# A change to a kernel

A Trainium2 kernel in raw Bass. Each change is traced through the code before it is run; then its result is given, and at the end why.

## The inputs

From the reference program:

~~~python
D_MODEL = 1024
BATCH = 1
SEQ = 1024
DEPTH = 1
RWKV_HEADS = 8
RWKV_HEAD_DIM = 64
RWKV_DIM = RWKV_HEADS * RWKV_HEAD_DIM
DECAY_LORA = 64
ICLR_LORA = 64
GATE_LORA = 128
RWKV_GN_EPS = 64e-5
FOX_HEADS = 8
FOX_HEAD_DIM = 64
FOX_DIM = FOX_HEADS * FOX_HEAD_DIM
Q_BLOCK = 128
SSM_HEADS = 16
SSM_HEAD_DIM = 64
SSM_DIM = SSM_HEADS * SSM_HEAD_DIM
SSM_GROUPS = 2
SSM_STATE = 128
CONV_WIDTH = 4
SSD_CHUNK = 128
SSM_CONV_DIM = SSM_DIM + 2 * SSM_GROUPS * SSM_STATE
NORM_EPS = 1e-5
N_BRANCHES = 3
RWKV_COLS = 3 * RWKV_DIM + DECAY_LORA + ICLR_LORA + GATE_LORA
FOX_COLS = 3 * FOX_DIM + FOX_HEADS
SSM_COLS = SSM_DIM + SSM_CONV_DIM + SSM_HEADS
GATE_COLS = N_BRANCHES * D_MODEL
OFF_FOX = RWKV_COLS
OFF_SSM = OFF_FOX + FOX_COLS
OFF_GATE = OFF_SSM + SSM_COLS
IN_COLS = OFF_GATE + GATE_COLS
N_EXPERTS = 32
N_EXPERT_GROUPS = 4
EXPERTS_PER_GROUP = N_EXPERTS // N_EXPERT_GROUPS
TOP_K = 2
D_EXPERT = 512
DISPATCH_BLOCK = 128
DEEPNORM_ALPHA = (2 * DEPTH) ** 0.25
~~~

The reference program's inputs, by name, type and shape:

~~~text
x: float32 [1, 1024, 1024]
w_in: float32 [1, 1024, 8984]
rwkv_mu: float32 [1, 1792]
rwkv_w0: float32 [1, 512]
rwkv_w_up: float32 [1, 64, 512]
rwkv_a0: float32 [1, 512]
rwkv_a_up: float32 [1, 64, 512]
rwkv_g_up: float32 [1, 128, 512]
rwkv_k_k: float32 [1, 512]
rwkv_k_a: float32 [1, 512]
rwkv_r_k: float32 [1, 512]
rwkv_gn_g: float32 [1, 512]
rwkv_gn_b: float32 [1, 512]
fox_f_bias: float32 [1, 8]
ssm_conv_w: float32 [1, 4, 1536]
ssm_conv_b: float32 [1, 1536]
ssm_dt_bias: float32 [1, 16]
ssm_a_log: float32 [1, 16]
ssm_d: float32 [1, 16]
ssm_norm_g: float32 [1, 1024]
gate_bias: float32 [1, 3, 1024]
w_br_rwkv: float32 [1, 512, 1024]
w_br_fox: float32 [1, 512, 1024]
w_br_ssm: float32 [1, 1024, 1024]
w_out: float32 [1, 1024, 1024]
ln1_g: float32 [1, 1024]
ln1_b: float32 [1, 1024]
router_w: float32 [1024, 32]
router_bias: float32 [32]
exp_w_gate: float32 [1, 32, 1024, 512]
exp_w_up: float32 [1, 32, 1024, 512]
exp_w_down: float32 [1, 32, 512, 1024]
ln2_g: float32 [1, 1024]
ln2_b: float32 [1, 1024]
~~~

## The kernel

This version passes the check below. Parts that the changes do not touch are left out, as marked.

~~~python
from contextlib import ExitStack
import numpy as np
import concourse.bass as bass
from concourse import mybir
F32 = mybir.dt.float32
F32R = mybir.dt.float32r
BF16 = mybir.dt.bfloat16
I32 = mybir.dt.int32
U32 = mybir.dt.uint32
ALU = mybir.AluOpType
ACT = mybir.ActivationFunctionType
AX = mybir.AxisListType
P = 128
D = 1024
T = 1024
KD = D // P
NT = T // P
HALF = 512
RH, HD = 8, 64
RT = RH * HD // P
FH = 8
SH, SG, SN = 16, 2, 128
ST = SH * HD // P
NCONV = 12
TAPS = 4
E, EG, EPG = 32, 4, 8
DE = 512
FF = DE // P
OVER = 15
N_BLOCKS = E + OVER
N_LISTED = N_BLOCKS + N_BLOCKS % 2
# ... lines 32 to 37 left out
T_Z, T_XBC = 22, 30
T_GATE = 42
N_TILES = 66
GATES_IN_SI = [3 * KD - 2, 3 * KD - 1]
GATES_IN_RI, GATES_IN_RC, GATE_IN_FA, GATE_IN_RO = [KD + 5, KD + 6], [KD + 7], KD + 4, KD + 3
GATES_AHEAD = [GATE_IN_RO, GATE_IN_FA] + GATES_IN_RI + GATES_IN_RC
# ... lines 44 to 50 stand in the diff
MATS = {}
_at = 0
for _name, _n in (("ident", P), ("ones", P), ("before", P), ("before_or_at", P), ("head_ones", P), ("experts", E),
                  ("group_of", E), ("slot0", N_LISTED), ("row0", 16), ("over_ids", 16),
                  ("reset", T)):
    MATS[_name] = _at
# ... lines 57 to 59 left out
def constant_matrices():
    m = np.zeros((P, N_MATS), np.float32)
    i, j = np.arange(P)[:, None], np.arange(P)[None, :]
    def put(name, what):
        m[:, MATS[name]:MATS[name] + what.shape[1]] = what
    put("ident", (i == j) * 1.0)
    put("ones", np.ones((P, P)))
# ... lines 67 to 77 left out
class Chain:
    def __init__(self, eng, sem, per_round=0):
        self.eng, self.sem, self.n, self.base, self.per_round = eng, sem, 0, 0, per_round
    def round(self, i):
        assert self.n in (0, self.per_round) or self.base is None, (self.n, self.per_round)
        self.base, self.n = i * self.per_round, 0
    def __call__(self, ins):
        self.n += 1
        ins.then_inc(self.sem, 1)
        self.eng.wait_ge(self.sem, self.base + self.n)
    def done(self):
        assert self.n == self.per_round, (self.n, self.per_round)
class Space:
# ... lines 91 to 102 left out
    def sb(self, name, shape, dt=F32):
        return self.ctx.enter_context(self.nc.sbuf_tensor(f"{self.stage}_sb_{name}", shape, dt))
    def ps(self, name, shape, dt=F32):
        return self.ctx.enter_context(self.nc.psum_tensor(f"{self.stage}_ps_{name}", shape, dt))
    def sem(self, name):
        self.sems.append(self.nc.alloc_semaphore(f"{self.stage}_{name}"))
        return self.sems[-1]
    def block(self):
        return self.nc.Block(no_gpsimd_drain=True)
def wait_apart(eng, sem, value, stood):
    eng.wait_ge(sem, value)
    eng.sem_inc(stood, 1)
def col(k, name, i=0):
    return k.cols[:, bass.ds(i + COLS[name], 1)]
def mat(k, name, n=P, at=0):
    m, at = (k.rwkv_mats, at - RWKV_MATS) if MATS[name] >= RWKV_MATS else (k.mats, at)
    return m[:, MATS[name] + at:MATS[name] + at + n]
# ... lines 120 to 126 left out
def project_parts(nc, out, w, x, halves=(0, 1)):
# ... lines 128 to 133 left out
def split(eng, high, low, full, rounded, count, done, stood):
    eng.sem_inc(stood, 1)
    eng.tensor_copy(high, full).then_inc(rounded, 1)
    wait_apart(eng, rounded, count, stood)
    eng.tensor_tensor(low, full, high, ALU.subtract).then_inc(done, 1)
class SplitWeights:
    def __init__(self, s, used, k):
        self.full = s.sb("w", [P, KD, P])
        self.high, self.low = [k.next_high, s.sb("w_high", [P, KD, P], F32R)], [k.next_low, s.sb("w_low", [P, KD, P], F32R)]
        self.loaded, self.rounded, self.ready, self.stood = (s.sem(n) for n in (
# ... lines 144 to 161 left out
class HalvedWeights:
    HK = KD // 2
    def __init__(self, s, used, k):
        self.full = s.sb("w", [P, self.HK, P])
        self.high, self.low = [k.next_high, s.sb("w_high", [P, KD, P], F32R)], [k.next_low, s.sb("w_low", [P, KD, P], F32R)]
        self.loaded, self.rounded, self.ready, self.stood = (s.sem(n) for n in (
# ... lines 168 to 189 left out
class UnitWeights:
    HK = KD // 2
    def __init__(self, s, used, k):
        self.full = s.sb("w", [P, self.HK, P])
        self.high, self.low = ([t[:, b * self.HK:(b + 1) * self.HK, :] for b in range(2)] for t in (k.next_high, k.next_low))
        self.loaded, self.rounded, self.ready, self.stood = (s.sem(n) for n in (
# ... lines 196 to 209 left out
BLK = 32
PER_HEAD = P // BLK
def rwkv_inputs(nc, k):
    with Space(nc, "ri") as s:
# ... lines 214 to 226 left out
        ps_x, ps_t = s.ps("x", [P, 2, HALF]), s.ps("t", [P, 2, HALF])
        (up_loaded, ch_out, tok_out, v_out, pairs_out, lb_in, inv_out) = (s.sem(n) for n in (
            "up_loaded", "ch_out", "tok_out", "v_out", "pairs_out", "lb_in", "inv_out"))
        (projected, lora_w, lora_a, norm_sum, bonus_sum, pairs_done, turned, v_turned) = (s.sem(n) for n in (
            "projected", "lora_w", "lora_a", "norm_sum", "bonus_sum", "pairs_done", "turned", "v_turned"))
# ... lines 232 to 261 left out
        with s.block() as block:
# ... lines 263 to 410 left out
                        last = nc.tensor.transpose(by_chunk(out)[:, c, :], src(c), mat(k, "ident"))
# ... lines 412 to 641 left out
            def _(dve):
# ... lines 643 to 712 left out
                for j in range(BLK - 1):
                    below, cols = BLK - 1 - j, j + 1
                    shape = [P, 2, below, cols]
# ... lines 716 to 726 left out
def rwkv_chunks(nc, k):
    with Space(nc, "rc") as s:
# ... lines 729 to 735 left out
        x, xt = ([k.room[:, 5 + 2 * n + b, :].rearrange("p (h t) -> p h t", h=RH) for b in range(2)] for n in range(2))
# ... lines 737 to 742 left out
        ps_l = [s.ps(f"l{n}", [P, HALF]) for n in range(2)]
# ... lines 744 to 752 left out
        zeroed, stood, s_summed = [s.sem(f"zeroed{b}") for b in range(2)], s.sem("stood"), s.sem("s_summed")
# ... lines 754 to 772 left out
        with s.block() as block:
# ... lines 774 to 805 left out
            def _(pe):
                mm = nc.tensor.matmul
# ... lines 808 to 871 left out
                def through(back, n):
                    c, b, first = back
                    if n == 0:
# ... lines 875 to 877 left out
                        for h in range(RH):
                            cols = slice(h * HD, h * HD + HD)
# ... lines 880 to 976 left out
            def _(act):
                copy = nc.scalar.copy
# ... lines 979 to 1008 left out
                def keep_gate(c):
# ... lines 1010 to 1013 left out
                    nc.scalar.activation(gate, ps_g[:, :, :].rearrange("p a b -> p (a b)"), ACT.Sigmoid,
                                         bias=col(k, "gate_bias", g)).then_inc(gate_kept, 1)
# ... lines 1016 to 1035 left out
def rwkv_merge(nc, k):
    with Space(nc, "ro") as s:
        g_up = [s.sb(f"g_up{b}", [P, P]) for b in range(2)]
        yc, sq, sd = ([s.sb(f"{n}{b}", [P, T]) for b in range(2)] for n in ("yc", "sq", "sd"))
        yn = s.sb("yn", [P, T])
        eps = s.sb("eps", [P, 1])
        high_o, low_o = (s.sb(f"{n}_o", [P, RT, T], F32R) for n in ("high", "low"))
        w_b = s.sb("w_b", [P, RT, P])
        high_b, low_b = ([s.sb(f"{m}_b{b}", [P, RT, P], F32R) for b in range(2)] for m in ("high", "low"))
# ... lines 1045 to 1063 left out
        with s.block() as block:
# ... lines 1065 to 1190 left out
            def _(dve):
                nc.vector.memset(eps[:, :], RWKV_EPS).then_inc(eps_set, 1)
                link = Chain(dve, last)
                def center(i):
                    dve.wait_ge(summed, i + 1)
                    if i >= 2:
                        dve.wait_ge(sq_ready, i - 1)
                    nc.vector.scalar_tensor_tensor(yc[i % 2][:, :], flat(ps_m[0]), -1.0 / HD, k.rwkv_oT[:, i, :],
                                                   ALU.mult, ALU.add).then_inc(centered, 1)
# ... lines 1200 to 1232 left out
DT_AT, SMALL, LOW_AT = 32, 48, 64
def fox_project(nc, k):
    with Space(nc, "fp") as s:
# ... lines 1236 to 1240 left out
        qk_high, qk_low = ([s.sb(f"qk_{n}{b}", [P, T], F32R) for b in range(2)] for n in ("high", "low"))
        c_high, c_low = (s.sb(f"c_{n}", [FH, T], F32R) for n in ("high", "low"))
        raw, ab, ln, sums = (k.room[0:SMALL, 6 + n, :] for n in range(4))
        fs, ds = slice(0, FH), slice(DT_AT, SMALL)
        carry, dt = k.room[0:SMALL, 4, :], ab[ds, :]
        bias, a_exp = s.sb("bias", [SMALL, 1]), s.sb("a_exp", [SMALL, 1])
        last_row = k.room[:, 5, KD * SMALL:KD * SMALL + P]
        qk_d = k.fox_qk.rearrange("n (t two) d s -> n t (two d) s", two=2)
        ps = [s.ps(f"t{b}", [P, 2, HALF]) for b in range(2)]
# ... lines 1250 to 1255 left out
        rounded, v_ready, small_ready, cums_stored, stood = (s.sem(n) for n in (
# ... lines 1257 to 1267 left out
        with s.block() as block:
# ... lines 1269 to 1344 left out
            def _(act):
                def keep_high(n):
                    act.wait_ge(projected, n + 3)
                    act.wait_ge(stored[n % 2], 32 * (n // 2) + 32)
                    nc.scalar.activation(qk_high[n % 2][:, :], ps[n % 2][:, :, :].rearrange("p a b -> p (a b)"), ACT.Copy,
                                         scale=HD ** -0.5 if n < pairs else 1.0).then_inc(copied, 1)
# ... lines 1351 to 1391 left out
                v.tensor_copy(last_row[:, :], mat(k, "ident")[:, P - 1:P].to_broadcast([P, P])).then_inc(row_ready, 1)
# ... lines 1393 to 1433 left out
def fox_attend(nc, k):
    with Space(nc, "fa") as s:
        PAIRS, LONG, QW = NT // 2, NT // 2, 32
# ... lines 1437 to 1445 left out
        ps_t, ps_u = s.ps("t", [P, NT, P]), s.ps("u", [P, LONG, P])
# ... lines 1447 to 1472 left out
        with s.block() as block:
# ... lines 1474 to 1492 left out
            def _(pe):
# ... lines 1494 to 1496 left out
                mm = nc.tensor.matmul
# ... lines 1498 to 1520 left out
                        t = nc.tensor.transpose(ps_u[:, j, :], p_short[:, j * P:(j + 1) * P], mat(k, "ident"))
# ... lines 1522 to 1527 left out
                        t = nc.tensor.transpose(ps_t[:, j, :], p_long[:, j * P:(j + 1) * P], mat(k, "ident"))
# ... lines 1529 to 1532 left out
                        t = nc.tensor.transpose(ps_t[:, j, :], p_long[:, j * P:(j + 1) * P], mat(k, "ident"))
# ... lines 1534 to 1571 left out
                        m = nc.tensor.transpose(ps_t[:, (i % 2) * 4 + t, :], o[:, i, t * P:(t + 1) * P], mat(k, "ident"))
                    m.then_inc(o_turned, 1)
            @block.scalar
            def _(act):
# ... lines 1576 to 1579 left out
                nc.scalar.activation(gate, ps_t[:, :, :].rearrange("p c t -> p (c t)"), ACT.Sigmoid,
                                     bias=col(k, "gate_bias", GATE_IN_FA)).then_inc(gate_kept, 1)
# ... lines 1582 to 1636 left out
                v.tensor_copy(eye[:, :], mat(k, "ident")).then_inc(consts, 1)
                v.tensor_scalar(far[:, :], mat(k, "before"), NEG, None, ALU.mult).then_inc(consts, 1)
# ... lines 1639 to 1679 left out
def ssm_inputs(nc, k):
    with Space(nc, "si") as s:
        spare = k.mixer_oT.rearrange("p a t -> p (a t)")
        raw = spare[:, 2 * T:3 * T + 8]
        acc = [spare[:, b * T:(b + 1) * T] for b in range(2)]
        out = [s.sb(f"out{b}", [P, T]) for b in range(2)]
        ps = [s.ps(f"t{b}", [P, 2, HALF]) for b in range(2)]
        ps_t = s.ps("turn", [P, NT, P])
        projected, copied, convolved, silu_done, kept, turned, turn_copied = (s.sem(n) for n in (
# ... lines 1689 to 1700 left out
        with s.block() as block:
# ... lines 1702 to 1719 left out
                        m = nc.tensor.transpose(ps_t[:, c, :], out[b][:, c * P:(c + 1) * P], mat(k, "ident"))
# ... lines 1721 to 1738 left out
            def _(act):
# ... lines 1740 to 1762 left out
                nc.scalar.activation(out[0][:, :], ps[0][:, :, :].rearrange("p a b -> p (a b)"), ACT.Sigmoid,
                                     bias=col(k, "gate_bias", GATES_IN_SI[0])).then_inc(gate_kept, 1)
# ... lines 1765 to 1787 left out
            def _(dve):
# ... lines 1789 to 1804 left out
                    link(nc.vector.tensor_scalar(a, raw[:, 8:8 + T], tap(t, 3), col(k, "conv_b", t), ALU.mult, ALU.add))
# ... lines 1806 to 1809 left out
                def scale(t):
# ... lines 1811 to 1827 left out
def ssm_mix(nc, k):
    PAIRS, PER = SH // 2, ST // SG
    with Space(nc, "sm") as s:
# ... lines 1831 to 1835 left out
        eps, started = s.sb("eps", [P, 1]), s.sb("started", [P, NT, SH])
# ... lines 1837 to 1855 left out
        with s.block() as block:
# ... lines 1857 to 1887 left out
            def _(pe):
                mm = nc.tensor.matmul
# ... lines 1890 to 1935 left out
                def sums(g):
# ... lines 1937 to 1961 left out
            def _(act):
# ... lines 1963 to 1990 left out
                def root(g):
# ... lines 1992 to 2037 left out
            def _(dve):
# ... lines 2039 to 2082 left out
                    v.scalar_tensor_tensor(y(i), y(i), col(k, "ssm_d", i), flat(ps_y), ALU.mult, ALU.add).then_inc(y_taken, 1)
# ... lines 2084 to 2090 left out
                def norm(g, lo, hi):
                    dve.wait_ge(inv_done, g + 1)
                    dve.wait_ge(squared, PER * (g + 1))
                    for j in range(lo, hi):
                        t = PER * g + j
                        v.scalar_tensor_tensor(y(t), y(t), col(k, "norm_g", t), acc[:, :], ALU.mult, ALU.mult).then_inc(normed, 1)
# ... lines 2097 to 2122 left out
def merge_branch(nc, k, n, made):
    n_c, at, o = RT, n * RT, k.mixer_oT
    with Space(nc, f"mg{n}") as s:
        w_b = s.sb("w_b", [P, RT, P])
        high_b, low_b = ([s.sb(f"{m}_b{b}", [P, RT, P], F32R) for b in range(2)] for m in ("high", "low"))
# ... lines 2128 to 2250 left out
def merge_ssm(nc, k):
    gates = [k.mixer_oT[:, c, :] for c in range(RT)] + [k.ssm[:, ST + c, :] for c in range(NCONV - ST)]
    with Space(nc, "mg2") as s:
        term = [k.ssm_zs, k.ssm_acc]
        banks = [s.ps(f"g{b}", [P, 2, HALF]) for b in range(4)]
        ps = banks[2:] + banks[:2]
        (used, gate_kept, o_rounded, o_ready, termed, summed, before_in) = (s.sem(m) for m in (
            "used", "gate_kept", "o_rounded", "o_ready", "termed", "summed", "before_in"))
        y_gated, y_squared, squares_summed, root_done, inv_done, normed, eps_set = (s.sem(m) for m in (
            "y_gated", "y_squared", "squares_summed", "root_done", "inv_done", "normed", "eps_set"))
        PER = ST // SG
        last, eps = k.ssm[:, ST - 1, :], s.sb("eps", [P, 1])
# ... lines 2263 to 2272 left out
        with s.block() as block:
            @block.sync
            def _(sp):
# ... lines 2276 to 2278 left out
                for i in range(KD):
# ... lines 2280 to 2290 left out
                    sp.dma_start(w.full[:, :, :], k.w_br[i, :, 2 * RT:2 * RT + ST, :]).then_inc(w.loaded, 16)
# ... lines 2292 to 2299 left out
            def _(pe):
                pe.sem_inc(used, 2)
                for t in range(n_own):
                    if t >= 4:
                        pe.wait_ge(gate_kept, t - 3)
                    if t == 3:
                        pe.wait_ge(root_done, 1)
# ... lines 2307 to 2319 left out
                            nc.tensor.matmul(ps[3][:, half, :], mat(k, "ones"), k.ssm_acc[:, at], start=True, stop=False)
                            m = nc.tensor.matmul(ps[3][:, half, :], mat(k, "ones"), k.ssm_zs[:, at], start=False, stop=True)
                        m.then_inc(squares_summed, 1)
                for i in range(KD):
# ... lines 2324 to 2329 left out
                    for half in range(2):
                        q = slice(half * HALF, (half + 1) * HALF)
                        for c in range(ST):
                            if i == 0:
                                pe.wait_ge(o_ready, half * ST + c + 1)
# ... lines 2335 to 2340 left out
            def _(act):
# ... lines 2342 to 2349 left out
                nc.scalar.activation(k.ssm_acc[:, :], flat(ps[3]), ACT.Ln, bias=eps[:, :], scale=1.0 / (PER * P)
                                     ).then_inc(root_done, 1)
                act.wait_ge(root_done, 1)
                nc.scalar.activation(k.ssm_acc[:, :], k.ssm_acc[:, :], ACT.Exp, scale=-0.5).then_inc(inv_done, 1)
                for i in range(n_own):
# ... lines 2355 to 2357 left out
                    if i == n_own - 2:
                        act.wait_ge(half_left, 1)
                        act.wait_ge(normed, PER)
                        for half in range(2):
                            if half == 1:
                                act.wait_ge(used, n_own + 2)
                            for c in range(ST):
                                nc.scalar.copy(k.x_high[:, c, tokens[half]], k.ssm[:, c, tokens[half]]).then_inc(o_rounded, 1)
                act.wait_ge(k.w_out_in[0], 16)
                act.wait_ge(o_ready, 2 * ST)
                nc.scalar.copy(k.first_w_high, k.w_out_raw[0]).then_inc(first_w_rounded, 1)
                act.wait_ge(k.w_out_in[1], 16)
                nc.scalar.copy(k.second_w_high, k.w_out_raw[1]).then_inc(second_w_rounded, 1)
                act.wait_ge(second_w_rounded, 1)
            @block.vector
            def _(dve):
                nc.vector.memset(eps[:, :], NORM_EPS).then_inc(eps_set, 1)
                nc.vector.scalar_tensor_tensor(last, last, col(k, "ssm_d", ST - 1), flat(k.last_y), ALU.mult, ALU.add).then_inc(taken, 1)
# ... lines 2376 to 2382 left out
                for t in range(PER, ST):
                    nc.vector.scalar_tensor_tensor(k.ssm[:, t, :], k.ssm[:, t, :], col(k, "norm_g", t), k.ssm_acc[:, :],
                                                   ALU.mult, ALU.mult).then_inc(normed, 1)
                dve.wait_ge(normed, PER)
                for half in range(2):
                    for c in range(ST):
                        dve.wait_ge(o_rounded, half * ST + c + 1)
                        nc.vector.tensor_tensor(k.x_low[:, c, tokens[half]], k.ssm[:, c, tokens[half]],
                                                k.x_high[:, c, tokens[half]], ALU.subtract).then_inc(o_ready, 1)
                dve.wait_ge(before_in, 16)
                for i in range(KD - 1):
# ... lines 2394 to 2404 left out
                    if i == 2:
                        dve.wait_ge(first_w_rounded, 1)
                        nc.vector.tensor_tensor(k.first_w_low, k.w_out_raw[0], k.first_w_high, ALU.subtract).then_inc(first_w_ready, 1)
# ... lines 2408 to 2410 left out
                for half, ready in ((0, (half_done, 1)), (1, (used, n_own + KD + 2))):
# ... lines 2412 to 2417 left out
                    if half == 0:
                        dve.wait_ge(summed, KD - 1)
                        dve.wait_ge(last_summed, 1)
                        dve.wait_ge(first_rounded, 1)
                        nc.vector.tensor_tensor(k.first_low, k.merged[:, :, 0:P], k.first_high, ALU.subtract).then_inc(first_ready, 1)
                dve.wait_ge(last_summed, 2)
                dve.wait_ge(first_ready, 1)
def layer_norm(nc, dve, link, r, out, ln, mv, stats, sd, halves, stood, aggregated, wait_root):
    v = nc.vector
# ... lines 2427 to 2438 stand in the diff
    idx_of, cand, sel, oh1, oh2 = (t[:, lo:hi, :] for t in (*grids, k.sel, *k.chosen))
    best, first, second, g_one, g_best = (t[:, 0:n_t * EG] for t in rows)
    def first_of_max(values, index, n, width, one_hot, value):
        shape = [P, n, width]
        link(v.tensor_reduce(value, values, AX.X, ALU.max))
        link(tt(one_hot, values, value.unsqueeze(2).to_broadcast(shape), ALU.is_lt))
        link(v.scalar_tensor_tensor(one_hot, one_hot, float(P), index, ALU.mult, ALU.add))
        link(v.tensor_reduce(first[:, 0:n], one_hot, AX.X, ALU.min))
        link(tt(one_hot, index, first[:, 0:n].unsqueeze(2).to_broadcast(shape), ALU.is_equal))
# ... lines 2448 to 2451 left out
    link(tt(sel, k.aff[:, lo:hi, :], bias[:, :].unsqueeze(1).to_broadcast([P, n_t, E]), ALU.add))
    first_of_max(by_group(sel), by_group(idx_of), n_t * EG, EPG, by_group(oh1), best)
    link(v.scalar_tensor_tensor(cand, oh1, NEG, sel, ALU.mult, ALU.add))
    first_of_max(by_group(cand), by_group(idx_of), n_t * EG, EPG, by_group(oh2), second)
    link(tt(second, second, best, ALU.add))
    first_of_max(by_tile(second), idx_of[:, :, 0:EG], n_t, EG, by_tile(g_one), g_best[:, 0:n_t])
    of_group = g_one.unsqueeze(2).to_broadcast([P, n_t * EG, EPG])
    link(tt(by_group(oh1), by_group(oh1), of_group, ALU.mult))
    link(tt(by_group(oh2), by_group(oh2), of_group, ALU.mult))
def out_project(nc, k):
    with Space(nc, "op") as s:
        w_raw = k.w_out_raw
        w_high = [k.first_w_high, k.second_w_high] + [s.sb(f"w_high{n}", [P, 2, D], F32R)[:, :, :] for n in (2, 3)]
        w_low = [k.first_w_low] + [s.sb(f"w_low{n}", [P, 2, D], F32R)[:, :, :] for n in (1, 2, 3)]
        high, low = ([first, s.sb(f"{n}1", [P, KD, P], F32R)] for n, first in (("high", k.first_high), ("low", k.first_low)))
        r = [s.sb(f"r{b}", [P, D]) for b in range(2)]
        x1 = [s.sb(f"x1{b}", [P, D]) for b in range(2)]
# ... lines 2469 to 2479 stand in the diff
        x_in = [s.sem(f"x_in{b}") for b in range(2)]
        stored = [s.sem(f"stored{b}") for b in range(2)]
        w_in = k.w_out_in
        w_rounded, w_ready, high_ready, low_ready = (s.sem(n) for n in ("w_rounded", "w_ready", "high_ready", "low_ready"))
        (ln_in, router_in, projected, mixed, aggregated, root_done, x1_ready, turned, turn_copied,
         logits_done, logits_copied, aff_ready, eps_set, last, halves, stood) = (s.sem(n) for n in (
             "ln_in", "router_in", "projected", "mixed", "aggregated", "root_done", "x1_ready", "turned",
             "turn_copied", "logits_done", "logits_copied", "aff_ready", "eps_set", "last",
# ... lines 2488 to 2493 stand in the diff
                    body(2 * i + b, b)
        with s.block() as block:
            @block.sync
            def _(sp):
                for b in range(2):
                    sp.sem_inc(stored[b], 16)
                for n in range(2):
                    sp.dma_start(ln[:, n, :], k.ln1[n:n + 1, :].partition_broadcast(P)).then_inc(ln_in, 16)
                sp.dma_start(w_r[:, :, :], k.router_w).then_inc(router_in, 16)
                sp.dma_start(b_r[:, :], k.router_b.partition_broadcast(P)).then_inc(router_in, 16)
                def load(t, b):
                    sp.dma_start(r[b][:, :], x_rows[bass.ds(t, 1)].rearrange("a p d -> (a p) d")).then_inc(x_in[b], 16)
                def store(t, b):
                    sp.wait_ge(x1_ready, t + 3)
                    sp.dma_start(x1_rows[bass.ds(t, 1)].rearrange("a p d -> (a p) d"), x1[b][:, :]).then_inc(stored[b], 16)
                load(0, 0)
                load(1, 1)
# ... lines 2511 to 2516 stand in the diff
                for b in range(2):
                    sp.wait_ge(stored[b], 16 + 8 * NT)
            @block.gpsimd
            def _(pool):
                def round_off(t, b):
                    pool.wait_ge(projected, t + 1)
                    nc.gpsimd.tensor_copy(high[b][:, :, :], k.merged[:, :, bass.ts(t, P)]).then_inc(high_ready, 1)
                pool.sem_inc(high_ready, 1)
                round_off(1, 1)
                with pool.Fori(1, NT // 2) as i:
# ... lines 2527 to 2529 left out
            def _(pe):
                mm = nc.tensor.matmul
                pe.sem_inc(projected, 2)
                def part(b, h, d):
                    at = slice(h * HALF, (h + 1) * HALF)
                    return times(nc, ps[b][:, h, :], (high[b][:, d, :], low[b][:, d, :]),
                                 (w_high[d // 2][:, d % 2, at], w_low[d // 2][:, d % 2, at]), d == 0, d == KD - 1)
# ... lines 2537 to 2544 left out
                def mix(t, b, halves=(0, 1)):
                    if halves[0] == 0:
                        pe.wait_ge(low_ready, t + 1)
                        pe.wait_ge(mixed, t + 1)
                    for h in halves:
                        for d in range(KD):
                            m = part(b, h, d)
# ... lines 2552 to 2572 stand in the diff
                        turn(2 * i + b - 1, 1 - b)
                        logits(2 * i + b - 2, b)
                mix(NT - 2, 0)
                turn(NT - 3, 1)
                logits(NT - 4, 0)
                logits(NT - 3, 1)
                mix(NT - 1, 1, (0,))
# ... lines 2580 to 2588 stand in the diff
            def _(act):
                act.sem_inc(turn_copied, 2)
                act.sem_inc(logits_copied, 2)
                act.sem_inc(logits_done, 2)
                act.wait_ge(eps_set, 1)
                for n in range(2, KD // 2):
                    act.wait_ge(w_in[n], 16)
# ... lines 2596 to 2616 stand in the diff
                        out_of_psum(2 * i + b - 1, 1 - b)
                        keep_logits(2 * i + b - 2, b)
                out_of_psum(NT - 3, 1)
# ... lines 2620 to 2636 stand in the diff
            def _(dve):
                v = nc.vector
                v.memset(eps[:, :], LN_EPS).then_inc(eps_set, 1)
                dve.sem_inc(mixed, 2)
                dve.sem_inc(x1_ready, 2)
                dve.sem_inc(turned, 2)
                def rest(t, b):
                    dve.wait_ge(high_ready, t + 1)
                    dve.wait_ge(projected, t + 1)
                    v.tensor_tensor(low[b][:, :, :], k.merged[:, :, bass.ts(t, P)], high[b][:, :, :], ALU.subtract
                                    ).then_inc(low_ready, 1)
                dve.sem_inc(low_ready, 1)
                for n in range(1, KD // 2):
                    if n == KD // 2 - 1:
                        rest(1, 1)
# ... lines 2652 to 2657 stand in the diff
                    link.base = t * 3
                    dve.wait_ge(x_in[b], (t - b) * 8 + 16)
                    dve.wait_ge(projected, t + 3)
                    v.scalar_tensor_tensor(r[b][:, :], r[b][:, :], ALPHA, ps[b][:, :, :].rearrange("p a b -> p (a b)"),
                                           ALU.mult, ALU.add).then_inc(mixed, 1)
# ... lines 2663 to 2669 stand in the diff
                        norm(2 * i + b, b)
                        rest(2 * i + b + 2, b)
                picking = Chain(dve, picks)
# ... lines 2673 to 2682 stand in the diff
def route(nc, k):
    with Space(nc, "rt") as s:
        def grid(name):
            return s.sb(name, [P, NT, E])
        eq, pos = (grid(n) for n in ("eq", "pos"))
        oh1, oh2 = k.chosen
        filled = s.sb("filled", [P, E, NT - 1])
        both, upto, before, again = (s.sb(n, [P, E * NT]) for n in ("both", "upto", "before", "again"))
# ... lines 2691 to 2701 left out
        ps_idle, IDLE_PRODUCTS = s.ps("idle", [P, HALF]), 6
# ... lines 2703 to 2705 left out
        with s.block() as block:
            @block.vector
            def _(dve):
                v, link = nc.vector, Chain(dve, last)
# ... lines 2710 to 2715 left out
                tt(before[:, :], upto[:, :], both[:, :], ALU.subtract).then_inc(picked, 1)
# ... lines 2717 to 2719 left out
                link(v.tensor_tensor_scan(iota[:, :], mat(k, "ones"), mat(k, "ones"), -1.0, ALU.mult, ALU.add))
                dve.wait_ge(counted, 1)
                more = [P, E, NT - 1]
                link(tt(filled[:, :, :], ps_count[:, 0:E].unsqueeze(2).to_broadcast(more),
                        mat(k, "slot0", NT - 1, 1).unsqueeze(1).to_broadcast(more), ALU.is_gt))
                link(v.tensor_reduce(over[:, :], filled[:, :, :], AX.X, ALU.add))
                link(v.tensor_tensor_scan(over_end[:, :], one_e[:, :], over[:, :], 0.0, ALU.mult, ALU.add))
                link(tt(over_slot[:, :], over_end[:, :], over[:, :], ALU.subtract))
                link(ts(over_slot[:, :], over_slot[:, :], float(P), float((E - 1) * P), ALU.mult, ALU.add))
                link(tt(over_slot[:, :], over_slot[:, :], mat(k, "slot0", E), ALU.subtract))
                dve.wait_ge(ranked, 1)
                link(ts(pos[:, :, :], ps_rank[:, :, :], float(P), None, ALU.is_ge))
                link(tt(pos[:, :, :], pos[:, :, :], over_slot[:, :].unsqueeze(1).to_broadcast([P, NT, E]), ALU.mult))
# ... lines 2733 to 2741 left out
                shape = [P, NT, N_LISTED]
                for j in range(2):
# ... lines 2744 to 2746 left out
                    tt(at_place[:, j], iota[:, :].unsqueeze(1).to_broadcast([P, NT, P]),
                       place[:, :, j:j + 1].to_broadcast([P, NT, P]), ALU.is_equal).then_inc(listed, 1)
# ... lines 2749 to 2756 left out
            def _(pe):
                mm = nc.tensor.matmul
                pe.wait_ge(picked, 2)
                mm(ps_count[:, 0:E], mat(k, "ones"), by_tile[1][:, NT - 1, :], start=True, stop=True).then_inc(counted, 1)
                mm(ps_rank[:, :, :], mat(k, "before"), by_tile[0], start=True, stop=False)
                pe.wait_ge(picked, 3)
                mm(ps_rank[:, :, :], mat(k, "ones"), by_tile[2], start=False, stop=True).then_inc(ranked, 1)
# ... lines 2764 to 2783 left out
            def _(act):
# ... lines 2785 to 2787 left out
                for part in range(2):
                    for h in range(2):
                        act.wait_ge(k.landing[part][h], 16)
                        nc.scalar.copy(part_half(k.high[part], h), part_half(k.landed[part], h)).then_inc(high_done, 1)
# ... lines 2792 to 2804 left out
def experts(nc, k):
    with Space(nc, "ex") as s:
        high, low = k.high, [s.sb(f"low{n}", [P, KD * DE], F32R) for n in range(3)]
        xb = k.xb
        gate, h = s.sb("gate", [P, DE]), s.sb("h", [P, DE])
        xt = [[s.sb(f"xt{b}{i}", [P, KD, P], F32R) for i in range(2)] for b in range(2)]
# ... lines 2811 to 2817 left out
        of_choice, both = [s.sb(f"of_choice{n}", [P, NT]) for n in range(2)], s.sb("both", [P, NT])
        affinity, summed, shared, over_last = (s.sem(n) for n in ("affinity", "summed", "shared", "over_last"))
# ... lines 2820 to 2892 left out
                        m = nc.tensor.transpose(ps_x[:, c, :], xb[b][:, c::KD], mat(k, "ident"))
# ... lines 2894 to 2910 left out
                        m = nc.tensor.transpose(ps_h[:, c, :], h[:, c::FF], mat(k, "ident"))
# ... lines 2912 to 3085 left out
def overflow_experts(nc, k):
    with Space(nc, "ov") as s:
        w_g, w_u, w_d = s.sb("w_g", [P, KD, DE]), s.sb("w_u", [P, KD, DE]), s.sb("w_d", [P, FF, D])
        xb, idx, row, w_idx = k.xb[0], s.sb("idx", [P, 1], U32), s.sb("row", [P, 1], U32), s.sb("w_idx", [P, 1], U32)
        xt, gate, h, ht = s.sb("xt", [P, KD, P]), s.sb("gate", [P, DE]), s.sb("h", [P, DE]), s.sb("ht", [P, FF, P])
# ... lines 3091 to 3109 left out
        with s.block() as block:
# ... lines 3111 to 3128 left out
            def _(pe):
                mm = nc.tensor.matmul
# ... lines 3131 to 3133 left out
                        m = nc.tensor.transpose(ps_x[:, c, :], xb[:, c::KD], mat(k, "ident"))
# ... lines 3135 to 3142 left out
                        m = nc.tensor.transpose(ps_h[:, c, :], h[:, c::FF], mat(k, "ident"))
# ... lines 3144 to 3170 left out
def combine(nc, k):
    with Space(nc, "cb") as s:
        x1 = [k.landed[n][:, :].rearrange("p (t d) -> p t d", d=D) for n in X1_LANDED]
        ln = k.landed[LAST_DOWN][:, :].rearrange("p (t d) -> p t d", d=D)
# ... lines 3175 to 3177 left out
        total, less, spread, sd = ([s.sb(f"{n}{b}", [P, 1]) for b in range(2)] for n in ("total", "less", "spread", "sd"))
        eps = s.sb("eps", [P, 1])
        ps = [s.ps(f"t{b}", [P, 2, HALF]) for b in range(2)]
        stored = [s.sem(f"stored{b}") for b in range(2)]
        y_in = [s.sem(f"y_in{t}") for t in range(NT)]
        (weights_ready, weighted, summed, mean_ready, squared, root_done, inv_ready, scaled, normed, eps_set) = (s.sem(n) for n in (
            "weights_ready", "weighted", "summed", "mean_ready", "squared", "root_done", "inv_ready", "scaled", "normed", "eps_set"))
        out_rows = k.out.rearrange("a (n p) d -> (a n) p d", p=P)
        IDLE_PRODUCTS = 16
        with s.block() as block:
# ... lines 3188 to 3212 left out
            def _(act):
# ... lines 3214 to 3222 left out
                for t in range(NT):
# ... lines 3224 to 3232 left out
                    nc.scalar.activation(sd[b][:, :], spread[b][:, :], ACT.Sqrt, bias=eps[:, :], scale=1.0 / D
                                         ).then_inc(root_done, 1)
# ... lines 3235 to 3237 left out
            def _(dve):
                v = nc.vector
                v.memset(eps[:, :], LN_EPS).then_inc(eps_set, 1)
# ... lines 3241 to 3250 left out
                def norm(t):
                    b = t % 2
                    dve.wait_ge(squared, t + 1)
                    v.scalar_tensor_tensor(r[b][:, :], r[b][:, :], less[b][:, :], ln[:, 0, :], ALU.add, ALU.mult
                                           ).then_inc(scaled, 1)
                    dve.wait_ge(root_done, t + 1)
                    v.reciprocal(sd[b][:, :], sd[b][:, :]).then_inc(inv_ready, 1)
                    dve.wait_ge(inv_ready, t + 1)
                    dve.wait_ge(scaled, t + 1)
                    if t >= 2:
                        dve.wait_ge(stored[b], 16 * (t // 2))
                    v.scalar_tensor_tensor(res[b][:, :], r[b][:, :], sd[b][:, :], ln[:, 1, :], ALU.mult, ALU.add
                                           ).then_inc(normed, 1)
# ... lines 3264 to 3281 left out
def trunk(nc, aps, stages=None):
    k = Trunk(aps)
    Space.held = []
    with ExitStack() as ctx:
        def sb(name, shape, dt=F32):
            return ctx.enter_context(nc.sbuf_tensor(name, shape, dt))
        k.mats = sb("mats", [P, RWKV_MATS])
        k.cols = sb("cols", [P, N_COLS])
        k.aff, k.sel = sb("aff", [P, NT, E]), sb("sel", [P, NT, E])
# ... lines 3291 to 3296 left out
        room = early.enter_context(nc.sbuf_tensor("room", [P, NCONV - SG, T], F32))
# ... lines 3298 to 3313 left out
        with ExitStack() as mixers:
            def mixer_sb(name, shape, dt=F32):
                return mixers.enter_context(nc.sbuf_tensor(name, shape, dt))
            k.mixer_oT = k.rwkv_oT = k.fox_oT = early.enter_context(
                nc.sbuf_tensor("mixer_oT", [P, RT, T], F32, side="right"))[:, :, :]
# ... lines 3319 to 3336 left out
            k.ssm = ssm_life.enter_context(nc.sbuf_tensor("ssm", [P, NCONV, T], F32, side="right"))
# ... lines 3338 to 3344 left out
            def over_ssm(name, shape, dt=F32):
                return early.enter_context(nc.sbuf_tensor(name, shape, dt, side="right"))[:, :, :]
            over_ssm("ssm_gates", [P, NCONV - ST, T])
# ... lines 3348 to 3354 left out
        with ExitStack() as landing:
            k.xb = [landing.enter_context(nc.sbuf_tensor(f"xb{n}", [P, D], F32)) for n in range(2)]
            k.landed = [landing.enter_context(nc.sbuf_tensor(f"landed{n}", [P, KD * DE], F32)) for n in range(3)]
            k.high = [landing.enter_context(nc.sbuf_tensor(f"high{n}", [P, KD * DE], F32R)) for n in range(3)]
            k.landing = [[landing.enter_context(nc.semaphore(f"landing{n}{h}")) for h in range(2)] for n in range(3)]
# ... lines 3360 to 3363 left out
def lay_out(inputs):
# ... lines 3365 to 3368 left out
    main = np.concatenate([w_in[:, :fox], w_in[:, fox:fox + 1024], w_in[:, ssm:ssm + 1024 + 1536], w_in[:, gate:]], axis=1)
    def tiles(w):
        kk, n = w.shape
        return np.ascontiguousarray(w.reshape(kk // P, P, n // P, P).transpose(2, 1, 0, 3))
    def rows(w):
        return np.ascontiguousarray(w.reshape(w.shape[0] // P, P, w.shape[1]).transpose(1, 0, 2))
    def per_channel(v):
        return v.reshape(-1, P).T
    cols = np.concatenate([
        per_channel(a["rwkv_mu"][0]), per_channel(a["rwkv_w0"][0]), per_channel(a["rwkv_a0"][0]),
# ... lines 3379 to 3385 stand in the diff
        "mats_d": constant_matrices(),
        "cols_d": np.ascontiguousarray(cols),
        "w_tiles": tiles(main),
        "w_fox_v": rows(w_in[:, fox + 1024:fox + 1536]),
        "w_small": rows(np.concatenate([w_in[:, fox + 1536:fox + 1544], np.zeros((D, 24), np.float32),
                                        w_in[:, gate - SH:gate]], axis=1)),
# ... lines 3392 to 3395 left out
        "w_br": np.concatenate([tiles(a["w_br_rwkv"][0]), tiles(a["w_br_fox"][0]), tiles(a["w_br_ssm"][0])], axis=2),
        "w_out": rows(a["w_out"][0]),
        "ln1": np.concatenate([a["ln1_g"], a["ln1_b"]]), "ln2": np.concatenate([a["ln2_g"], a["ln2_b"]]),
# ... lines 3399 to 3402 left out
def kernel(**inputs):
# ... lines 3404 to 3407 left out
    aps = {n: nc.dram_tensor(n, v.shape, mybir.dt.from_np(v.dtype), kind="ExternalInput").ap() for n, v in arrays.items()}
# ... lines 3409 to 3412 left out
~~~

## The check

Each version is built for the chip and then run in the instruction-level simulator with its race detector on. The run must end, and the outputs must be finite and agree with the reference within bounds. A version can fail by a data race, a semaphore race, a deadlock, NaN or inf, wrong values, a read of memory that it has not written, or a refusal by the build. The simulator fills memory that was never written with NaN and refuses most reads of bytes that still belong to an earlier tile. The race detector takes semaphore waits and drains, with what follows from them, as order. Queue order serves between TensorE's matmuls and transposes, except in the row-tile case below; on another engine it does not order a compute instruction's write after an earlier compute instruction's read, whatever the distance. It also counts as data races, when nothing orders them, two engines on one PSUM bank and 32-partition quadrant, reads included; two matmuls from different row tiles of one tiling mode into one bank and quadrant; and two Pool instructions in which different Q7 cores both read or both write the same 16 partitions, the cores being counted from each operand's start partition. A wait on an engine's compute instruction covers its earlier compute instructions. Most reads of SBUF or PSUM bytes last written under another tensor's name are refused, padding included.

## Change 1, to the kernel above

~~~diff
--- before.py
+++ after.py
@@ -44,7 +44,8 @@
 COLS = {}
 _at = 0
 for _name, _n in (("mu", 14), ("w0", RT), ("a0", RT), ("k_k", RT), ("k_a", RT), ("r_k", RT), ("gn_g", RT), ("gn_b", RT),
-                  ("conv_w", TAPS * NCONV), ("conv_b", NCONV), ("ssm_d", ST), ("norm_g", ST), ("gate_bias", 3 * KD)):
+                  ("conv_w", TAPS * NCONV), ("conv_b", NCONV), ("ssm_d", ST), ("norm_g", ST), ("gate_bias", 3 * KD),
+                  ("ln1_g", KD), ("ln1_b", KD)):
     COLS[_name] = _at
     _at += _n
 N_COLS = _at
@@ -2427,12 +2428,12 @@
     link(v.bn_stats(stats[:, 0, :], r[:, 0:HALF]))
     v.bn_stats(stats[:, 1, :], r[:, HALF:D]).then_inc(halves, 1)
     wait_apart(dve, halves, aggregated[2], stood)
-    v.bn_aggr(mv[:, :], stats[:, :, :]).then_inc(*aggregated[:2])
+    v.bn_aggr(mv, stats[:, :, :]).then_inc(*aggregated[:2])
     dve.wait_ge(aggregated[0], aggregated[2])
-    link(v.scalar_tensor_tensor(r[:, :], r[:, :], mv[:, 0:1], ln[:, 0, :], ALU.subtract, ALU.mult))
+    link(v.scalar_tensor_tensor(out, r[:, :], mv[:, 0:1], ln[:, 0, :], ALU.subtract, ALU.mult))
     wait_root()
-    link(v.reciprocal(sd[:, :], sd[:, :]))
-    return v.scalar_tensor_tensor(out, r[:, :], sd[:, :], ln[:, 1, :], ALU.mult, ALU.add)
+    link(v.reciprocal(sd, sd))
+    return v.scalar_tensor_tensor(out, out, sd, ln[:, 1, :], ALU.mult, ALU.add)
 def choose_experts(nc, k, link, bias, grids, rows, lo, hi):
     v, n_t = nc.vector, hi - lo
     tt = v.tensor_tensor
@@ -2469,11 +2470,15 @@
         ln = s.sb("ln", [P, 2, D])
         w_r, b_r = s.sb("w_r", [P, KD, E]), s.sb("b_r", [P, E])
         xt = [s.sb(f"xt{b}", [P, KD, P]) for b in range(2)]
-        stats, mv, sd, eps = s.sb("stats", [P, 2, 6]), s.sb("mv", [P, 2]), s.sb("sd", [P, 1]), s.sb("eps", [P, 1])
+        stats, mv, sd, eps = s.sb("stats", [P, 2, 6]), s.sb("mv", [P, NT, 2]), s.sb("sd", [P, NT]), s.sb("eps", [P, 1])
+        w_g, w_b, w_sums, raw = (s.sb("w_g", [P, KD, E]), s.sb("w_b", [P, KD, E]), s.sb("w_sums", [P, 2, E]),
+                                 s.sb("raw", [P, NT, E]))
+        w_scaled, sums_done, sums_kept, centering, centered = (s.sem(n) for n in (
+            "w_scaled", "sums_done", "sums_kept", "centering", "centered"))
         warm, table_in = s.sb("warm", [P, 1]), s.sem("table_in")
         grids = [s.sb(n, [P, NT, E]) for n in ("idx_of", "cand")]
         rows = [s.sb(n, [P, NT * EG]) for n in ("best", "first", "second", "g_one", "g_best")]
-        picks, IDLE_PRODUCTS = s.sem("picks"), 18
+        picks = s.sem("picks")
         ps = [s.ps(f"t{b}", [P, 2, HALF]) for b in range(2)]
         ps_t = s.ps("turn", [P, KD, P])
         ps_l = [s.ps(f"l{b}", [P, HALF]) for b in range(2)]
@@ -2488,6 +2493,8 @@
              "halves", "stood"))
         x_rows = k.x.rearrange("a (n p) d -> (a n) p d", p=P)
         x1_rows = k.x1_d.rearrange("(n p) d -> n p d", p=P)
+        def of_tile(grid, t):
+            return grid[:, bass.ds(t, 1), :].rearrange("p a e -> p (a e)")
         def tiles(eng, body):
             with eng.Fori(0, NT // 2) as i:
                 for b in range(2):
@@ -2511,6 +2518,7 @@
                 with sp.Fori(0, NT // 2 - 1) as i:
                     for b in range(2):
                         store(2 * i + b, b)
+                        sp.wait_ge(turned, 2 * i + b + 3)
                         load(2 * i + b + 2, b)
                 for b in range(2):
                     store(NT - 2 + b, b)
@@ -2552,21 +2560,26 @@
                     if halves[-1] == 1:
                         m.then_inc(projected, 1)
                 def turn(t, b):
-                    pe.wait_ge(x1_ready, t + 3)
+                    pe.wait_ge(mixed, t + 3)
                     pe.wait_ge(turn_copied, t + 2)
                     for c in range(KD):
-                        m = nc.tensor.transpose(ps_t[:, c, :], x1[b][:, c * P:(c + 1) * P], mat(k, "ident"))
+                        m = nc.tensor.transpose(ps_t[:, c, :], r[b][:, c * P:(c + 1) * P], mat(k, "ident"))
                     m.then_inc(turned, 1)
                 def logits(t, b):
                     pe.wait_ge(turn_copied, t + 3)
                     pe.wait_ge(logits_copied, t + 1)
                     for c in range(KD):
-                        m = mm(ps_l[b][:, 0:E], xt[b][:, c, :], w_r[:, c, :], start=(c == 0), stop=(c == KD - 1))
+                        m = mm(ps_l[b][:, 0:E], xt[b][:, c, :], w_g[:, c, :], start=(c == 0), stop=(c == KD - 1))
                     m.then_inc(logits_done, 1)
                 first_mix()
                 mix(1, 1)
                 turn(0, 0)
-                pe.wait_ge(router_in, 32)
+                pe.wait_ge(w_scaled, 2)
+                for n, scaled in enumerate((w_g, w_b)):
+                    for c in range(KD):
+                        m = mm(ps_l[0][:, (n + 1) * E:(n + 2) * E], mat(k, "ones"), scaled[:, c, :], start=(c == 0),
+                               stop=(c == KD - 1))
+                m.then_inc(sums_done, 1)
                 with pe.Fori(1, NT // 2 - 1) as i:
                     for b in range(2):
                         mix(2 * i + b, b)
@@ -2580,9 +2593,6 @@
                 turn(NT - 2, 0)
                 mix(NT - 1, 1, (1,))
                 logits(NT - 2, 0)
-                pe.wait_ge(mixed, NT + 1)
-                for n in range(IDLE_PRODUCTS):
-                    mm(ps[0][:, n % 2, :], high[1][:, n % KD, :], w_high[n % 4][:, 0, 0:HALF], start=True, stop=True)
                 turn(NT - 1, 1)
                 logits(NT - 1, 1)
             @block.scalar
@@ -2596,21 +2606,23 @@
                     nc.scalar.copy(w_high[n], w_raw[n]).then_inc(w_rounded, 1)
                 def root(t):
                     act.wait_ge(aggregated, t + 1)
-                    nc.scalar.activation(sd[:, :], mv[:, 1:2], ACT.Sqrt, bias=eps[:, :]).then_inc(root_done, 1)
+                    nc.scalar.activation(sd[:, bass.ds(t, 1)], of_tile(mv, t)[:, 1:2], ACT.Sqrt, bias=eps[:, :]
+                                         ).then_inc(root_done, 1)
                 def out_of_psum(t, b):
                     act.wait_ge(turned, t + 3)
                     act.wait_ge(logits_done, t + 1)
                     nc.scalar.copy(xt[b][:, :, :], ps_t[:, :, :]).then_inc(turn_copied, 1)
                 def keep_logits(t, b):
                     act.wait_ge(logits_done, t + 3)
-                    nc.scalar.copy(k.aff[:, bass.ds(t, 1), :].rearrange("p a e -> p (a e)"), ps_l[b][:, 0:E]
-                                   ).then_inc(logits_copied, 1)
+                    nc.scalar.copy(of_tile(raw, t), ps_l[b][:, 0:E]).then_inc(logits_copied, 1)
                 root(0)
                 root(1)
                 out_of_psum(0, 0)
-                def affinity(t, b):
-                    act.wait_ge(logits_done, t + 3)
-                    nc.scalar.activation(k.aff[:, t, :], ps_l[b][:, 0:E], ACT.Sigmoid).then_inc(aff_ready, 1)
+                act.wait_ge(sums_done, 1)
+                nc.scalar.copy(w_sums[:, :, :].rearrange("p n e -> p (n e)"), ps_l[0][:, E:3 * E]).then_inc(sums_kept, 1)
+                def affinity(t):
+                    act.wait_ge(centered, t - (NT - 2) + 2)
+                    nc.scalar.activation(k.aff[:, t, :], k.aff[:, t, :], ACT.Sigmoid, scale=-1.0).then_inc(aff_ready, 1)
                 with act.Fori(1, NT // 2 - 1) as i:
                     for b in range(2):
                         root(2 * i + b)
@@ -2620,17 +2632,17 @@
                 root(NT - 2)
                 keep_logits(NT - 4, 0)
                 keep_logits(NT - 3, 1)
-                act.wait_ge(logits_copied, NT)
-                nc.scalar.activation(k.aff[:, 0:NT - 2, :], k.aff[:, 0:NT - 2, :], ACT.Sigmoid).then_inc(aff_ready, 1)
+                act.wait_ge(centered, 1)
+                nc.scalar.activation(k.aff[:, 0:NT - 2, :], k.aff[:, 0:NT - 2, :], ACT.Sigmoid, scale=-1.0).then_inc(aff_ready, 1)
                 nc.scalar.activation(warm[:, :], eps[:, :], ACT.Sqrt).then_inc(table_in, 1)
                 out_of_psum(NT - 2, 0)
+                out_of_psum(NT - 1, 1)
                 root(NT - 1)
                 act.wait_ge(root_done, NT)
                 act.wait_ge(table_in, 1)
                 nc.scalar.activation(warm[:, :], eps[:, :], ACT.Sigmoid).then_inc(table_in, 1)
-                affinity(NT - 2, 0)
-                out_of_psum(NT - 1, 1)
-                affinity(NT - 1, 1)
+                affinity(NT - 2)
+                affinity(NT - 1)
                 act.wait_ge(aff_ready, 3)
                 act.wait_ge(table_in, 2)
             @block.vector
@@ -2652,6 +2664,10 @@
                     if n >= 2:
                         dve.wait_ge(w_rounded, n - 1)
                     v.tensor_tensor(w_low[n], w_raw[n], w_high[n], ALU.subtract).then_inc(w_ready, 1)
+                dve.wait_ge(router_in, 32)
+                for n, (scaled, name) in enumerate(((w_g, "ln1_g"), (w_b, "ln1_b"))):
+                    v.tensor_tensor(scaled[:, :, :], w_r[:, :, :], k.cols[:, COLS[name]:COLS[name] + KD].unsqueeze(2).to_broadcast(
+                        [P, KD, E]), ALU.mult).then_inc(w_scaled, 1)
                 dve.wait_ge(ln_in, 32)
                 def norm(t, b):
                     link = Chain(dve, last)
@@ -2663,7 +2679,7 @@
                     dve.wait_ge(mixed, t + 3)
                     dve.wait_ge(stored[b], (t - b) * 8 + 16)
                     dve.wait_ge(turned, t + 1)
-                    layer_norm(nc, dve, link, r[b], x1[b][:, :], ln, mv, stats, sd, halves, stood, (aggregated, 1, t + 1),
+                    layer_norm(nc, dve, link, r[b], x1[b][:, :], ln, of_tile(mv, t), stats, sd[:, bass.ds(t, 1)], halves, stood, (aggregated, 1, t + 1),
                                lambda: dve.wait_ge(root_done, t + 1)).then_inc(x1_ready, 1)
                 with dve.Fori(0, NT // 2 - 1) as i:
                     for b in range(2):
@@ -2673,10 +2689,28 @@
                 experts = mat(k, "experts", E).unsqueeze(1).to_broadcast([P, NT, E])
                 picking(v.tensor_copy(grids[0][:, :, :], experts))
                 norm(NT - 2, 0)
-                dve.wait_ge(router_in, 32)
+                center = Chain(dve, centering)
+                n_t = NT - 2
+                shape = [P, n_t, E]
+                aff, mean, root = k.aff[:, 0:n_t, :], mv[:, 0:n_t, 0:1].to_broadcast(shape), sd[:, 0:n_t].unsqueeze(2).to_broadcast(shape)
+                sums = [w_sums[:, n, :].unsqueeze(1).to_broadcast(shape) for n in range(2)]
+                dve.wait_ge(sums_kept, 1)
+                center(v.tensor_tensor(aff, sums[0], mean, ALU.mult))
+                dve.wait_ge(logits_copied, NT)
+                center(v.tensor_tensor(aff, aff, raw[:, 0:n_t, :], ALU.subtract))
+                center(v.tensor_tensor(aff, aff, root, ALU.mult))
+                v.tensor_tensor(aff, aff, sums[1], ALU.subtract).then_inc(centered, 1)
+                def center_last(t, b):
+                    dve.wait_ge(logits_done, t + 3)
+                    center(v.scalar_tensor_tensor(k.aff[:, t, :], w_sums[:, 0, :], mv[:, t, 0:1], ps_l[b][:, 0:E],
+                                                  ALU.mult, ALU.subtract))
+                    v.scalar_tensor_tensor(k.aff[:, t, :], k.aff[:, t, :], sd[:, t:t + 1], w_sums[:, 1, :],
+                                           ALU.mult, ALU.subtract).then_inc(centered, 1)
                 dve.wait_ge(aff_ready, 1)
                 choose_experts(nc, k, picking, b_r, grids, rows, 0, NT - 2)
                 norm(NT - 1, 1)
+                center_last(NT - 2, 0)
+                center_last(NT - 1, 1)
                 dve.wait_ge(aff_ready, 3)
                 choose_experts(nc, k, picking, b_r, grids, rows, NT - 2, NT)
 UNUSED = 2 * T
@@ -3379,7 +3413,7 @@
         per_channel(a["rwkv_k_k"][0]), per_channel(a["rwkv_k_a"][0]), per_channel(a["rwkv_r_k"][0]),
         per_channel(a["rwkv_gn_g"][0]), per_channel(a["rwkv_gn_b"][0]), per_channel(a["ssm_conv_w"][0]),
         per_channel(a["ssm_conv_b"][0]), per_channel(np.repeat(a["ssm_d"][0], HD)), per_channel(a["ssm_norm_g"][0]),
-        per_channel(a["gate_bias"][0])], axis=1)
+        per_channel(a["gate_bias"][0]), per_channel(a["ln1_g"][0]), per_channel(a["ln1_b"][0])], axis=1)
     return {
         "x": a["x"],
         "x_t": np.ascontiguousarray(a["x"][0].T.reshape(KD, P, T)),
~~~

### Trace

1. Hunks in order.
- `COLS`: adds `ln1_g` and `ln1_b`, KD = 8 columns each.
- `layer_norm`: `mv` and `sd` become ready APs; the centered product goes to `out`, and `r` is kept.
- Allocations: `mv` [P,8,2], `sd` [P,8], `w_g`, `w_b`, `w_sums`, `raw`, five semaphores; `IDLE_PRODUCTS` goes.
- Helper `of_tile`.
- sync: a wait on `turned` before each reload of `r[b]`.
- tensor: `turn` reads `r[b]` after `mixed`; `logits` uses `w_g`; column sums go to `ps_l[0]` columns 32 to 95; idle products removed.
- scalar: per-tile roots, logits into `raw`, copy of the sums, sigmoid with scale -1, tail reordered.
- vector: `w_scaled` products, per-tile statistics, centering of `k.aff`, `center_last`.
- `lay_out`: two more `per_channel` blocks.

2. Is the algebra right? With S0 the column sum of g·w and S1 that of b·w, the vector code forms (S0·mean − raw)·inv − S1. Negated by `scale=-1.0`, it is (raw − S0·mean)·inv + S1, which is the product of the normalized row with the router. Transpose c holds channels cP+p, and `v.reshape(-1, P).T` puts channel cP+p at [p, c]. Both new columns stand last in `COLS` and last in the concatenation. The values close.

3. Does anything destroy `r[b]` before the transposes? `layer_norm` now writes `out`. The next writer is `load(2i+b+2, b)`, behind `sp.wait_ge(turned, 2 * i + b + 3)`. `turned` is seeded with 2, so i=0, b=0 needs 3, which is turn(0); i=2, b=1 needs 8, which is turn(5). The store before it waits `x1_ready, t + 3`, which covers the vector reads. Closed by the new wait.

4. Statistics. `root(t)` writes column t of `sd` after `aggregated, t + 1`; the reciprocal follows `root_done, t + 1`. `layer_norm` still has three linked instructions per tile, matching `link.base = t * 3`: first `bn_stats`, the centering and the reciprocal. `out` is written, waited on through `link`, then read. The later reads of `mv[:, 0:6]` and `sd[:, 0:6]` are by the same engine after waits on those writes. Closed.

5. Start order, for a deadlock. The vector engine waits `router_in, 32` (two loads issued early), makes `w_scaled` 2, then runs norm(0). PE turn(0) waits `mixed` 3, given by norm(0), then `w_scaled` 2, already made. ACT root(0) and root(1) need `aggregated` 1 and 2; norm(1) needs `projected` 4 from mix(1,1), which precedes turn(0) on PE. No cycle.

6. Who touches `ps_l[0]` around the sums? PE writes columns 32 to 95 and executes `m.then_inc(sums_done, 1)`. The second group's start flag clears only bits, and the first group is finished. ACT then does `act.wait_ge(sums_done, 1)` and copies `ps_l[0][:, E:3 * E]`, incrementing `sums_kept`. The next PE write into that bank is `logits(0, 0)` in trip i=1, b=0, into columns 0 to 31. Does anything make it wait for the ACT read?

7. The PE waits after `sums_done` in that trip are these:
- mix(2,0): `low_ready` 3 and `mixed` 3.
- turn(1,1): `mixed` 4 and `turn_copied` 3.
- logits(0,0): `turn_copied` 3 and `logits_copied` 1.

`turn_copied` is seeded with 2, and its third increment is `out_of_psum(0, 0)`, which ACT issues before the sums copy. `logits_copied` is seeded with 2. `sums_kept` is not awaited on PE at all.

8. Is there an indirect order through the vector engine? `low_ready` 3 comes from rest(2,0), after norm(0), which needs `root_done` 1. `mixed` 4 comes from the start of norm(1), before even `root_done` 2. Both roots precede the sums copy on ACT. The first ACT item after the copy is root(2), needed by norm(2). None of the three calls needs norm(2). Pool's `high_ready` depends on `projected` only. `turn_copied` 4, which would cover the copy, is first awaited by logits(1,1) and turn(2,0), both after logits(0,0). The only wait on `sums_kept` is the vector engine's, after norm(6).

9. So the ACT read of `ps_l[0]` and the PE writes of logits(0,0) have no order between them. The columns are disjoint, but the bank and all four quadrants are the same. The Trainium skill's PSUM page says that a PE write with a ScalarE read on one bank and quadrant collides even at disjoint columns. mix(2,0) puts a long stretch of matmuls between them, so they would rarely meet in time, but elapsed time is no order for the detector.

10. Remaining places. At the tail, `center_last(6, 0)` waits `logits_done` 9, which is 2 seeds plus seven tiles. logits(7) then writes `ps_l[1]`, another bank, and the last ACT read of `ps_l[0]`, keep_logits(4), is covered by `logits_copied` 8. `raw` tiles 0 to 5 are covered by the same wait. `centered` reaches 1, 2, 3, and `affinity` waits 2 and 3. Closed.

11. Tail deadlock. ACT `out_of_psum(7)` waits `turned` 10; turn(7) waits `mixed` 10 from the start of norm(7) and `turn_copied` 9 from tile 6. norm(7) needs `aff_ready` 1, given before that, and then `root_done` 8 from root(7), which follows `out_of_psum(7)`. The `mixed` increment precedes the root wait in norm(7), so no cycle. The removed idle products take only their own `mixed` wait with them.

12. Space: `w_g`, `w_b` and `raw` add 1 KiB each per partition, `w_sums` 256 bytes, the rest little. The total cannot be formed from the printed lines.

13. The vector products have legal SBUF operands, and `center_last` has a single PSUM tensor input. What remains is steps 6 to 9: the missing order between the sums copy and logits(0,0) holds on every schedule. The forecast is a PSUM bank data race between ACT and PE; a small chance of passing is left for a detector that needs them close in time.

Verdict before the run: it fails with a data race (chance of passing: 13 in 100).

### Result

The version failed with a data race.

~~~text
PsumBankConflict: PSUM bank conflict (core 0): PE WRITE(op_ps_l0) and the earlier Activation READ(op_ps_l0) both use PSUM bank 6, partitions 0-31, and nothing orders them: the earlier instruction is Activation instruction #640 and engine PE is only synchronized with Activation instructions through #639.
Prior Instruction I-13911 : ACT TensorCopy wait:S[op_sums_done]>=1 out=[dt.float32@op_sb_w_sums_set:[[64, 128], [1, 64]]] in=[dt.float32@op_ps_l0_set+32:[[512, 128], [1, 64]]]  update:S[op_sums_kept]++1
Current Instruction I-13641 :  PE Matmult wait:S[op_logits_copied]>=R[PE_tmp_13638] out=[dt.float32@op_ps_l0_set:[[512, 128], [1, 32]]] in=[dt.float32@op_sb_w_g_set:[[256, 128], [1, 32]], dt.float32@op_sb_xt0_set:[[1024, 128], [1, 128]]] start_tensor_calc=True stop_tensor_calc=False tile_size=(128, 128) tile_position=(0, 0) 
~~~

## Trying a fix

Steps 6 to 9 found it: the message's Activation READ, instruction I-13911 on op_ps_l0 from column 32, is the sums copy; PE I-13641, waiting on op_logits_copied, is logits(0, 0). PE must wait for sums_kept to reach 1 before entering the loop.

~~~diff
--- before.py
+++ after.py
@@ -2581,4 +2581,5 @@
                                stop=(c == KD - 1))
                 m.then_inc(sums_done, 1)
+                pe.wait_ge(sums_kept, 1)
                 with pe.Fori(1, NT // 2 - 1) as i:
                     for b in range(2):
~~~

Every later write to ps_l[0] now follows the copy. The wait closes no cycle: before the copy ACT needs only root(0), root(1) and out_of_psum(0, 0), which rest on mix(0), mix(1) and turn(0), all issued earlier on PE. sums_kept gains a second waiter but no second increment, and no space is added. A fault in the rewritten tail or in left-out lines could still have been hidden. Chance of passing: 87 in 100.

The patched version passed the check.

The pass confirms the wait; nothing was run on a chip. The patch cures the fault but adds more order than needed: mix(2,0) and turn(1,1) lose their overlap with the copy. "Must wait ... before entering the loop" is too strong; a wait before logits(0,0) suffices. "ACT needs only" is false: `act.wait_ge(sums_done, 1)` also precedes the copy, its products issued earlier on PE, so no cycle follows.

## Why change 1 failed

The Trainium skill's PSUM page decides it: a PE write and a ScalarE read on one bank and quadrant collide, disjoint columns included. Before the change, ACT read this bank for logits alone, and `logits_copied` covered each such read that a later logits write followed.

On a chip the hazard is real only if the two overlap, which was not run; mix(2,0) and turn(1,1) lie between. If they did, that page gives `PSUM_COLLISION` and wrong data.

The trace in hindsight. Steps 6 to 8 decided it: they listed every PE wait up to logits(0,0) and showed that each can be met without the copy. Recounting gives the same values: `mixed` 3 and 4, `turn_copied` 3 and then 4, `turned` 3 and 8, `logits_done` 9, `centered` 1 to 3. Step 9's "would rarely meet in time" is an estimate, not run. Step 12 formed no total; the reported failure came in simulation, so the build had space. The passing run of the patched version supports the closings of steps 2, 3, 10 and 11 in the simulator.

To carry over. When a change parks an extra result in spare columns of a PSUM bank, list the waits before the next TensorE write to the same bank and quadrant and find one that covers the evacuating read, directly or through another engine; a semaphore incremented just before that read does not.
